# A change to a kernel

A Trainium2 kernel in Tile. Each change is traced through the code before it is run; then its result is given, and at the end why.

## The inputs

From the reference program:

~~~python
D_MODEL = 1024
BATCH = 1
SEQ = 256
DEPTH = 1
GRID_W = 64
N_MEM = 256
EPS = 1e-6
ATT_HEADS = 8
ATT_KV_HEADS = 2
ATT_HEAD_DIM = 64
ATT_WIDTH = ATT_HEADS * ATT_HEAD_DIM
KV_WIDTH = ATT_KV_HEADS * ATT_HEAD_DIM
ROPE_THETA = 10000.0
Q_BLOCK = 128
SGU_GROUPS = 4
SGU_WIDTH = 512
SGU_GROUP_CH = SGU_WIDTH // SGU_GROUPS
SGU_CHUNK = 128
IN_COLS = ATT_WIDTH + 2 * KV_WIDTH + 2 * SGU_WIDTH + 2 * D_MODEL
X_HEADS = 4
X_HEAD_DIM = 128
X_WIDTH = X_HEADS * X_HEAD_DIM
N_GROUPS = 4
EXPERTS_PER_GROUP = 4
N_EXPERTS = N_GROUPS * EXPERTS_PER_GROUP
TOP_K = 2
D_EXPERT = 512
DEPTH_2 = 2
N_MIXERS = 4
HEADS_PER_GROUP = 4
GROUP_WIDTH = D_MODEL // N_MIXERS
HD = GROUP_WIDTH // HEADS_PER_GROUP
MIX_WIDTH = N_MIXERS * GROUP_WIDTH
NSA_HEADS = HEADS_PER_GROUP
NSA_CMP_LEN = 32
NSA_CMP_STRIDE = 16
NSA_CMP_HIDDEN = 4 * HD
NSA_SEL_LEN = 64
NSA_TOPK = 16
NSA_WINDOW = 512
DIFF_HEADS = HEADS_PER_GROUP
DIFF_QK_DIM = HD // 2
DIFF_V_DIM = HD
GLA_HEADS = HEADS_PER_GROUP
HG_DK = HD
def setup_inputs(seed=0):
    out = dict(first_inputs(seed))
    for name, value in second_inputs(seed + 1).items():
        if name != "x":
            out[name + "_2"] = value
    return out
def setup_inputs(seed=0):
    import zlib
    import numpy as np
    out = dict(_drawn_inputs(seed))
    spreads = {}
    factors = {'nsa_qk_gain_2': 3.591,
     'diff_qk_gain_2': 3.562,
     'gla_norm_2': 2.947,
     'hgrn_norm_2': 3.634,
     'ple_norm_2': 19.249,
     'diff_lambda_2': 2.776,
     'diff_norm_2': 4.055}
    for name, (base, spread) in spreads.items():
        noise = np.random.default_rng([zlib.crc32(name.encode()), seed]).standard_normal(out[name].shape)
        drawn = base * np.exp(spread * noise) if base else spread * noise
        out[name] = __import__('jax').numpy.asarray(drawn.astype(out[name].dtype))
    for name, factor in factors.items():
        out[name] = (out[name] * factor).astype(out[name].dtype)
    return out
~~~

## The kernel

This version passes the check below. Parts that the changes do not touch are left out, as marked.

~~~python
import math
from contextlib import ExitStack, contextmanager
from functools import partial
from types import SimpleNamespace
import numpy as np
import concourse.bass as bass
import concourse.tile as tile
from concourse import mybir
from concourse._compat import with_exitstack
F32 = mybir.dt.float32
F32R = mybir.dt.float32r
BF16 = mybir.dt.bfloat16
I32 = mybir.dt.int32
# ... lines 14 to 16 left out
AX = mybir.AxisListType
PSUM = bass.MemoryType.PSUM
S = 256
# ... lines 20 to 25 left out
def _rows(w, rows):
    k, n = w.shape
    return w.reshape(k // (128 * rows), rows, 128, n).transpose(0, 2, 1, 3)
def _gcol(g):
    return g.reshape(-1, 128).T
def _constants():
    f = np.float32
    r = np.arange(128)
    c = {}
    c["ident"] = np.eye(128, dtype=f)
    c["fold32"] = np.eye(32, dtype=f)[r % 32]
    ones = np.concatenate([r[:, None] < r[None, :], np.ones((128, 128), bool)], 1)
    c["before"] = np.where(ones, np.uint16(0x3F80), np.uint16(0)).view(f)
    c["uincl"] = (r[:, None] <= r[None, :]).astype(f)
# ... lines 40 to 46 stand in the diff
        m = same & ((r[:, None] // lv) % 2 == 0) & ((r[None, :] // lv) % 2 == 1)
        c[f"lev{lv}"] = m.astype(f)[:, (r // lv) % 2 == 1]
    rows = S // 64
    row_ids = np.repeat(np.arange(rows), 64).astype(f)
    col_ids = np.tile(np.arange(64), rows).astype(f)
    inv = (f(10000.0) ** (-np.arange(16, dtype=f) / f(16))).astype(f)
    ang = np.concatenate([row_ids[:, None] * inv, col_ids[:, None] * inv], -1).astype(f)
    cc, ss = np.cos(ang), np.sin(ang)
    c["cos"] = np.repeat(cc, 2, 1).reshape(2, 128, 64).transpose(1, 0, 2).reshape(128, 128)
    sg = np.stack([-ss, ss], -1).reshape(S, 64)
    c["sin"] = sg.reshape(2, 128, 64).transpose(1, 0, 2).reshape(128, 128)
    n = np.arange(15)
    ok = (n[None, :] * 16 + 31) <= np.arange(S)[:, None]
    okp = np.zeros((2, 128, 16), f)
    okp[:, :, :15] = ok.reshape(2, 128, 15)
    c["cmpok"] = okp.transpose(1, 0, 2).reshape(128, 32)
    bb = np.full((2, 128, 16), NEG, f)
    bb[:, :, :15] = np.where(ok, f(0), f(NEG)).reshape(2, 128, 15)
# ... lines 65 to 84 left out
_ORDER1 = (
    "mn ck0 ck1 cv0 cv1 xn q0 q1 q2 tb ro v0 v1 ln u0 u1 tq h0 h1 g0 h2 h3 g1 h4 h5 g2 h6 h7 g3 s0 s1 "
# ... lines 87 to 91 left out
MIX1 = dict(t8=3, t4=5, g8=2, e4=4, early=("rows", "qk", "sq", "w_sT", "v", "k_z", "g8", "e4", "tmp2"))
MIX2 = dict(t8=3, g3=3, g2=2, f4=2, qn=1, early=("at", "g3", "ld", "zg", "zh", "gqt", "gkt", "gb", "k2", "vsw", "nk_t", "nq_t", "hid", "cbl", "hv", "sm"))
_QPERM = np.concatenate([np.arange(h * 64, h * 64 + 64) for p in range(4) for h in (p, p + 4)])
def _layout(i):
    a = {}
    cat = np.concatenate
    a["x"] = i["x"].reshape(2, 128, D).transpose(1, 0, 2)
    a["mem"] = i["mem"].reshape(2, 128, D).transpose(1, 0, 2)
    a["consts"] = cat([np.asarray(v, np.float32) for v in _CONSTS.values()], 1)
# ... lines 101 to 108 left out
    q, k, v, su, sv, ga, gb = np.split(w, [512, 640, 768, 1280, 1792, 2816], axis=1)
# ... lines 110 to 118 left out
    gu = np.stack([i["w_gate"][0], i["w_up"][0]], 1).reshape(16, 2, 2, 4, 128, 512)
    a["w_gu1"] = gu.transpose(0, 1, 2, 4, 3, 5)
    a["w_d1"] = i["w_down"][0].reshape(16, 4, 128, 2, 512).transpose(0, 3, 2, 1, 4)
    for l in range(2):
        off = np.cumsum([0] + _IN2)
        w = i["w_in_2"][l]
        (nq, kc, vc, ks, vs, kw, vw, ng, dq, dk, dv, gq, gk, gv, glr, gog, rq, rf, ri, rog) = (
            w[:, a0:a1] for a0, a1 in zip(off[:-1], off[1:]))
# ... lines 127 to 133 left out
        a[f"gc_{l}"] = np.stack([np.tile(g[0], 2), np.tile(g[2], 2), np.tile(g[3], 2), np.tile(g[1], 2),
                                 np.tile(dg[0], 4), np.tile(dg[1], 4)], 1)
        a[f"norms_{l}"] = cat([np.tile(i["diff_norm_2"][l], 4), np.tile(i["gla_norm_2"][l], 4),
                               np.tile(i["hgrn_norm_2"][l], 4)]).reshape(1, -1)
# ... lines 138 to 147 left out
    gu = np.stack([i["moe_w_gate_2"][0], i["moe_w_up_2"][0]], 1).reshape(8, 2, 2, 4, 128, 7, 512)
    a["w_gu2"] = gu.transpose(0, 5, 1, 2, 4, 3, 6)
    a["w_d2"] = i["moe_w_down_2"][0].reshape(8, 7, 2, 2, 128, D).transpose(0, 1, 2, 4, 3, 5)
    a["lb"] = i["hgrn_lb_logits_2"].reshape(1, 512)
    return {k: np.ascontiguousarray(v) for k, v in a.items()}
# ... lines 153 to 161 left out
        self.early, self.first, self.rest = early, first, rest
    def tile(self, shape, dt, name, tag=None, **k):
        return (self.first if (tag or name) in self.early else self.rest).tile(shape, dt, name=name, tag=tag or name, **k)
class _Prog:
    def __init__(self, ctx, tc, io, dump):
        self.tc, self.nc, self.io, self.dump_to = tc, tc.nc, io, dump
# ... lines 168 to 174 left out
        self.ahead, self.once = [], []
        self.rs_ins = None
        self.sp = None
# ... lines 178 to 181 left out
        self.psC = _Banks(*ones)
        self.psD, self.psL = _Banks(pairs[0]), _Banks(pairs[1])
        self.psG = _Banks(ones[0], pairs[2], ones[1], pairs[2])
        self.psS, self.psO = _Banks(pairs[2], pairs[2], ones[0]), _Banks(ones[1])
        self.consts = self.cp.tile([128, _CW], F32, name="consts")
        self.ident = self.c("ident")
        self.x = self.cp.tile([128, 2, D], F32, name="xres")
        self.ss = self.cp.tile([128, 2, 4], F32, name="ss_x")
        self.ss_n, self.gates = 0, []
        self.side = []
# ... lines 192 to 198 left out
        self.mm_ins = None
# ... lines 200 to 203 left out
    def phase(self, name, hl, raw=0, early=(), whole=False, **counts):
        self.counts = counts
        with ExitStack() as ctx:
            pool = lambda n, bufs: ctx.enter_context(self.tc.tile_pool(name=name + n, bufs=bufs))
            first, dead = self.raws, early and pool("_e", 2)
# ... lines 209 to 218 left out
        self.sp = None
    def c(self, name):
        o, w = _COFF[name]
        return self.consts[:, o:o + w]
# ... lines 223 to 226 left out
        return self.sp.tile([128, 2048], dt, name=name, tag="t8", bufs=self.counts["t8"])
# ... lines 228 to 230 left out
        return self.sp.tile(shape, dt, name=name, tag=tag, bufs=self.counts[tag])
    def bank(self, pool, name):
        return pool.take(name)
    def load(self, ap, cols=2048):
        if self.ahead:
            return self.ahead.pop(0)
        if self.turn_of == len(self.raws) and self.once:
            w = self.once.pop(0)
            self.nc.sync.dma_start(w[:, :cols], ap)
            return w
        w = self.raws[self.turn_of % len(self.raws)].tile([128, 2048], F32, name="raw")
        self.turn_of += 1
        self.nc.sync.dma_start(w[:, :cols], ap)
        return w
# ... lines 245 to 260 left out
    def split(self, src):
# ... lines 262 to 268 left out
        lo = nc.vector.tensor_tensor(wl, src, wh.bitcast(F32), op=ALU.subtract)
# ... lines 270 to 273 left out
    def weights(self, ap, kt):
# ... lines 275 to 279 left out
        def at(k, c0=0, c1=cols):
# ... lines 281 to 283 left out
    def later(self, chunks, do):
        self.late.append([chunks, do])
    def run_late(self, whole=False):
        due, self.late = self.late, []
        for n, do in due:
            if whole or n <= 1:
                for ins in do():
                    self.behind((ins,), (self.last_split[0 if ins.ins.engine == mybir.EngineType.Activation else 1],))
            else:
                self.late.append([n - 1, do])
    def behind(self, ins, last):
        for i, to in zip(ins, last):
            if not to:
                continue
            self.tc.add_manual_dep(i.ins, to.ins.name, mybir.DependencyInfo(
                mybir.DependencyClass.NoSync, mybir.DependencyReason.DATA), reason="issue order")
# ... lines 300 to 303 left out
        self.mm_ins = nc.tensor.matmul(out, lhs[0], rhs[0], start=False, stop=last)
    def warm(self, n):
        ps = self.bank(self.psC, "ps_w")
        for _ in range(n):
            ins = self.nc.tensor.matmul(ps, self.still, self.still[:, None, :].to_broadcast([128, 4, 128]), start=True, stop=True)
# ... lines 309 to 315 left out
    def rsqrt(self, dst, src, mul, add, n, pool=False):
# ... lines 317 to 330 left out
    def zero(self, t, to=0.0):
        self.behind((self.nc.gpsimd.memset(t, to),), (self.rs_ins,))
    def squares(self, c, n, ts=(0, 1)):
        w = D // n
        for t in ts:
            ins = self.nc.scalar.activation(self.junk[:, :w], self.x[:, t, c * w:(c + 1) * w], AF.Square,
# ... lines 337 to 343 left out
    def scale_by(self, x, rs):
        nc = self.nc
        xs = self.t8("xs").rearrange("p (t d) -> p t d", t=2)
        for c in range(2):
            sl = slice(c * 512, (c + 1) * 512)
# ... lines 349 to 369 left out
    def split_evac(self, hi, lo, src, scale=None):
        nc = self.nc
        if scale is None:
            return nc.scalar.copy(hi, src), nc.vector.tensor_tensor(lo, src, hi.bitcast(F32), op=ALU.subtract)
        return (nc.scalar.activation(hi, src, AF.Identity, scale=scale),
                nc.vector.scalar_tensor_tensor(lo, src, scale, hi.bitcast(F32), op0=ALU.mult, op1=ALU.subtract))
    def transposed(self, xs, gain, pool=None, tag="t8"):
# ... lines 377 to 379 left out
        for k2 in range(4):
# ... lines 381 to 385 left out
            for k in range(2):
                kk = 2 * k2 + k
                ins = self.split_evac(hi[:, kk], lo[:, kk], ps[:, k], gain[:, kk:kk + 1])
        self.gates, self.tr_ins = [()] * 2 + [ins] * 8, ins
        return hi, lo
    def part_out(self, w, ps, xt, k0, n, g, first, last):
# ... lines 392 to 396 left out
        if last:
            xs = self.x[:, :, g * 256:(g + 1) * 256]
            nc.vector.tensor_tensor(xs, xs, ps, op=ALU.add)
            self.squares(g, 4)
    def turned(self, src, name, pool):
        ps = self.bank(pool, name).rearrange("p (c t) -> p c t", c=2)
        for c in range(2):
            for t in range(2):
                self.nc.tensor.transpose(ps[:, c, t * 128:(t + 1) * 128], src(c, t), self.ident)
        return ps
# ... lines 407 to 410 left out
        nc.vector.tensor_reduce(mx, sc, axis=AX.X, op=ALU.max, negate=True)
# ... lines 412 to 417 left out
        ps = self.turned(lambda c, t: pr[:, t, c * 128:(c + 1) * 128], "ps_p", self.psS)
# ... lines 419 to 422 left out
        nc, io = self.nc, self.io
# ... lines 424 to 631 left out
        steps = dict(mn=mem_norm, xn=norm, ln=unit_norm, tb=tables, ro=rotate, tq=turn_qk, cn=cross_norm)
# ... lines 633 to 644 left out
        nc, io = self.nc, self.io
# ... lines 646 to 649 left out
        nc, io = self.nc, self.io
# ... lines 651 to 659 left out
        lg = self.bank(self.psB, "ps_lg")[:, :2 * n].rearrange("p (t n) -> p t n", t=2)
# ... lines 661 to 669 left out
    def small(self, name, *shape):
        return self.sp.tile([128, *shape], F32, name=name, bufs=1)
    def fill(self, n=1):
        for _ in range(n):
            if self.side:
                self.side.pop(0)()
    def before(self, v):
        nc = self.nc
        m, n = v.shape[1:]
        gt, eq, r = self.small("bf_gt", m, n, n), self.small("bf_eq", m, n, n), self.small("bf_r", m, n)
        sh = [128, m, n, n]
        other, own = v[:, :, None, :].to_broadcast(sh), v[:, :, :, None].to_broadcast(sh)
        lower = self.c("lower").rearrange("p (e o) -> p e o", o=8)[:, None, :n, :n].to_broadcast(sh)
        nc.vector.tensor_tensor(eq, other, own, op=ALU.is_equal)
        nc.vector.tensor_tensor(gt, other, own, op=ALU.is_gt)
        nc.vector.tensor_tensor(eq, eq, lower, op=ALU.mult)
        nc.vector.tensor_tensor(gt, gt, eq, op=ALU.add)
        nc.vector.tensor_reduce(r, gt, axis=AX.X, op=ALU.add)
        return r
# ... lines 689 to 691 left out
        nc.vector.tensor_reduce(m, v, axis=AX.X, op=ALU.max)
# ... lines 693 to 697 left out
        self.nc.vector.tensor_reduce(r, e, axis=AX.X, op=ALU.add)
        self.nc.vector.reciprocal(r, r)
        return r
    def top2(self, v, n, mask):
        nc = self.nc
        e = self.exps("top", v, n)
        nc.vector.tensor_tensor(e, e, mask, op=ALU.mult)
        nc.vector.tensor_tensor(e, e, self.shares("top_s", e, n)[:, :, None].to_broadcast([128, 2, n]), op=ALU.mult)
        return e
    def ranks(self, mask, n):
        nc = self.nc
        ps = self.bank(self.psC, "ps_rk")[:, :2 * n].rearrange("p (t n) -> p t n", t=2)
        before = self.c("before").bitcast(BF16)
# ... lines 711 to 713 left out
        rk = self.small("ranks", 2, n)
# ... lines 715 to 726 left out
        def low(t, c, last=None):
            sl = slice(c * 512, (c + 1) * 512)
            ins = nc.vector.scalar_tensor_tensor(l[:, t, sl], self.x[:, t, sl], rs[:, t:t + 1], h[:, t, sl].bitcast(F32),
                                                 op0=ALU.mult, op1=ALU.subtract)
            self.behind((ins,), (last,))
            return ins
        return (h, l), low, hi
    def gate_splits(self, rows, low, ev):
        self.last_ev = ev[7]
        self.gates = [(rows, low), (rows, ev[0][1]), (rows, ev[2][1]), (ev[1][0], ev[4][1]), (ev[4][0], ev[6][1]), ev[7]]
    def tokens_of(self, mask, n):
        ps = self.bank(self.psC, "ps_ct")[:, :n]
        for t in range(2):
            self.nc.tensor.matmul(ps, self.c("before").bitcast(BF16)[:, 128:], mask[:, t], start=t == 0, stop=t == 1)
        return ps
# ... lines 742 to 744 left out
        nc.vector.tensor_reduce(m, cnt, axis=AX.X, op=ALU.max)
        f = self.sp.tile([128, 1], I32, name="flag", bufs=1)
# ... lines 747 to 751 left out
        nc.vector.scalar_tensor_tensor(over, past[0], past[1], comb, op0=ALU.is_gt, op1=ALU.mult)
        some = nc.values_load(flag[0:1, 0:1])
        raws, self.raws, ahead, self.ahead = self.raws, [r for r in self.raws if r not in (self.base, self.hls[0])], self.ahead, []
# ... lines 755 to 800 left out
        self.raws, self.ahead = raws, ahead
# ... lines 802 to 806 left out
        nc, io = self.nc, self.io
        gain = self.gcols[:, 3]
        rs = self.rstd_x()
        self.once = [self.t8("x_t")]
        ps = self.logits(gain, self.w_r[0], 20, self.once[0])
        lg = self.small("lg", 2, 20)
        for t in range(2):
            nc.vector.scalar_tensor_tensor(lg[:, t], ps[:, t], rs[:, t:t + 1], self.b_r, op0=ALU.mult, op1=ALU.add)
        parts, low, rows = self.split_rows(rs)
        low(0, 0), low(0, 1)
        r = self.before(lg.rearrange("p t (s n) -> p (t s) n", n=4)).rearrange("p (t s) n -> p t s n", t=2)
        sh = [128, 2, 4, 4]
        sel = self.small("sel", 2, 4)
        selb = sel[:, :, :, None].to_broadcast(sh)
        mask = self.sp.tile([128, 2, 16], BF16, name="mask", bufs=1)
        groups = lambda a: a.rearrange("p t (g e) -> p t g e", g=4)
# ... lines 823 to 826 left out
        rk = self.ranks(mask, 16)
# ... lines 828 to 834 left out
        comb = self.small("comb", 2, 16)
# ... lines 836 to 838 left out
        st = {}
        def places(g):
            oh = self.sp.tile([128, 2, 4, 64], F32R, name="oh")
            for t in range(2):
                nc.vector.tensor_tensor(oh[:, t], self.c("slots")[:, None, :64].to_broadcast([128, 4, 64]),
                                        rk[:, t, 4 * g:4 * g + 4, None].to_broadcast([128, 4, 64]), op=ALU.is_equal)
            st["oh", g] = oh
            st["xe", g] = self.t8("xe").rearrange("p (k e s) -> p k e s", k=8, e=4)
        def gather(g, k):
            oh, xe = st["oh", g], st["xe", g]
            ps = self.bank(self.psC if g else self.psG, "ps_ga")[:, :256].rearrange("p (e s) -> p e s", e=4)
            for n, (t, h) in enumerate((t, h) for t in range(2) for h in range(2)):
                nc.tensor.matmul(ps, parts[h][:, t, k * 128:(k + 1) * 128], oh[:, t], start=n == 0, stop=n == 3)
            if k % 2:
                nc.vector.tensor_scalar(xe[:, k], ps, gain[:, k:k + 1], None, op0=ALU.mult)
            else:
                nc.scalar.activation(xe[:, k], ps, AF.Identity, scale=gain[:, k:k + 1])
# ... lines 856 to 862 left out
            oht = self.sp.tile([128, 256], F32R, name="oht", bufs=3)
            cw = self.sp.tile([128, 1], F32, name="cw", bufs=3)
# ... lines 865 to 869 left out
        def products(ps, xs, aps, first=True, last=True):
            ws = [self.load_halves(ap) for ap in aps]
            for k in range(4):
                for b in range(2):
                    nc.tensor.matmul(ps[64 * b:64 * b + 64], xs(k, b), ws[b][k // 2][:, k % 2 * 512:(k % 2 + 1) * 512],
                                     start=first and k == 0, stop=last and k == 3)
# ... lines 876 to 891 left out
            ht = self.sp.tile([128, 4, 128], F32, name="ht")
# ... lines 893 to 906 left out
                        self.mm_ins = nc.tensor.matmul(y[2 * t + c], st["oht", j][0][:, t * 128:(t + 1) * 128], o,
                                                       start=j + n == 0, stop=j == 7 and n == 1)
# ... lines 909 to 912 left out
        flag = self.overflow_flag(self.tokens_of(mask, 16), 64)
# ... lines 914 to 963 left out
        xs = self.scale_by(x, rq)
# ... lines 965 to 981 left out
    def mixer2(self, l):
        nc, io = self.nc, self.io
        one = lambda name, *shape: self.sp.tile([128, *shape], F32, name=name, bufs=1)
        rows = one("rows2", _R2W)
# ... lines 986 to 994 left out
        pos = one("pos", 2, 16)
# ... lines 996 to 1012 left out
        turned = partial(self.turned, pool=self.psS)
# ... lines 1014 to 1075 left out
        def narrow():
            w = self.weights(io[f"w_sm_{l}"], 8)
            ps = self.bank(self.psD, "ps_sm").rearrange("p (m t) -> p m t", m=2)
            self.proj_t(ps[:, 0], w, 0, xt, 8)
            for k in range(8):
                self.mm3(ps[:28, 1], w(k, 128, 156), [a[:, k, :] for a in xt], k == 0, k == 7)
            v.k2 = one("k2", 2, 256)
            for j in range(2):
                nc.vector.tensor_copy(v.k2[:64, j], ps[64 * j:64 * j + 64, 0])
                nc.scalar.copy(v.k2[64:, j, :255], ps[64 * j:64 * j + 64, 0, 1:])
            v.sm = self.sp.tile([28, 256], F32, name="sm", bufs=1)
            nc.vector.tensor_copy(v.sm, ps[:28, 1])
# ... lines 1088 to 1192 left out
        def to_mix(c2):
# ... lines 1194 to 1201 left out
            sl = slice(2 * c2, 2 * c2 + 2)
            self.split_evac(v.mix[0][:, sl], v.mix[1][:, sl], ps)
        def out(g, m):
# ... lines 1205 to 1208 left out
            w, bank, parts, n = v.out[g]
# ... lines 1210 to 1213 left out
        steps = dict(si=sparse_in, sn=sparse_norm, dn=diff_norm, dv=diff_v, nr=narrow, gi=gate_in, ga=gates, qk=linear_qk,
# ... lines 1215 to 1228 left out
    def linear_attention(self, qt, kt, b):
        nc = self.nc
        at = self.sp.tile([128, 8, 3, 128], F32, name="at", tag="at", bufs=1)
        zs, xk = [], []
        for _ in range(2):
# ... lines 1234 to 1241 left out
        def fill_z(z, e, lv, first=False):
            sl = slice(0, lv) if first else slice(lv, 2 * lv)
            part = lambda a: a.rearrange("p c (n s) -> p c n s", s=2 * lv)[:, :, :, sl]
            place = lambda a: a.rearrange("p c i (m s) -> p c (i m) s", s=min(lv, 64))
            if lv == 128:
                part = lambda a: a[:, :, 128:].rearrange("p c (m s) -> p c m s", s=64)
# ... lines 1248 to 1268 left out
        turn = [0]
        def level(lv, vv=None, out=None):
# ... lines 1271 to 1313 left out
            sh = [128, 8, 64 // lv, lv]
            if lv < 32:
                mask = self.c(f"lev{lv}").rearrange("p (n s) -> p n s", s=lv)[:, None].to_broadcast(sh).bitcast(U32)
# ... lines 1317 to 1326 left out
    def compressed(self, l, k2, pos, cw2, gc, q_t, ng, out):
        nc, io = self.nc, self.io
        ps = self.bank(self.psD, "ps_ch").rearrange("p (j c) -> p j c", j=2)
# ... lines 1330 to 1346 left out
        ps = self.bank(self.psD, "ps_cht")[:, :128].rearrange("p (j c n) -> p j c n", j=2, c=2)
# ... lines 1348 to 1354 left out
        for c in range(2):
            sh = [128, 4, 15]
            nc.vector.scalar_tensor_tensor(hv[:, c, :, :15], th[:, 1, c, None].to_broadcast(sh), 1.0,
                                           ps[:, 1, c, None, :15].to_broadcast(sh), op0=ALU.add, op1=ALU.mult)
        ps = self.bank(self.psD, "ps_cc")
# ... lines 1360 to 1376 left out
        ps = self.bank(self.psD, "ps_kct")
# ... lines 1378 to 1384 left out
        ps = self.bank(self.psD, "ps_cs")[:, :128].rearrange("p (t h n) -> p t h n", t=2, h=4)
# ... lines 1386 to 1391 left out
        nc.vector.tensor_reduce(mx, s3, axis=AX.X, op=ALU.max)
        nc.vector.tensor_tensor(s3, s3, mx[:, :, None].to_broadcast([128, 8, 15]), op=ALU.subtract)
        nc.scalar.activation(s3, s3, AF.Exp)
        nc.vector.tensor_reduce(mx, s3, axis=AX.X, op=ALU.add)
# ... lines 1396 to 1403 left out
        ps = self.bank(self.psD, "ps_pc")
# ... lines 1405 to 1408 left out
        ps = self.bank(self.psD, "ps_co").rearrange("p (c t) -> p c t", c=2)
# ... lines 1410 to 1451 left out
    def diff_head(self, l, q_t, k_t, lam):
# ... lines 1453 to 1463 left out
        def head(h):
# ... lines 1465 to 1467 left out
            for c in range(2):
                g = 2 * h + c
                u, r = g // 4, slice(32 * (g % 4), 32 * (g % 4) + 32)
# ... lines 1471 to 1477 left out
                for t in range(2):
                    sl = slice(t * 128, t * 128 + 128 * (t + 1))
                    m = mx[:, 2 * c + t:2 * c + t + 1]
                    nc.vector.tensor_reduce(m, sc[:, sl], axis=AX.X, op=ALU.max, negate=True)
                    nc.scalar.activation(pr[:, sl], sc[:, sl], AF.Exp, bias=m, accum_out=sm[:, 2 * c + t:2 * c + t + 1])
                prs.append(pr)
# ... lines 1484 to 1486 left out
            for c in range(2):
# ... lines 1488 to 1491 left out
                for n in range(3):
                    nc.tensor.transpose(ps[:, n], p[:, n * 128:(n + 1) * 128], self.ident)
                nc.scalar.copy(pts[:, c], ps[:, :3])
            return pts
        return head
    def ple_rows(self, l):
        nc, io = self.nc, self.io
        p = self.load(io[f"p_t_{l}"].rearrange("p k t -> p (k t)"), 512)
# ... lines 1500 to 1502 left out
        for t in range(2):
            for c in range(2):
# ... lines 1505 to 1508 left out
                nc.scalar.copy(pp[:, t, c * 512:(c + 1) * 512], ps)
        return pp
    def ple(self, l, pp=None):
# ... lines 1512 to 1514 left out
        xs = self.rms_x()
        pp = pp or self.ple_rows(l)
        xt = self.transposed(xs, self.gcols[:, 6 + 3 * l])
        for g in range(4):
# ... lines 1519 to 1522 left out
            sl = slice(g * 256, (g + 1) * 256)
            th = self.sp.tile([128, 2, 256], F32, name="ple_th")
            nc.scalar.activation(th, ps, AF.Tanh, scale=0.5)
            nc.vector.scalar_tensor_tensor(th, th, 1.0, pp[:, :, sl], op0=ALU.add, op1=ALU.mult)
            nc.vector.scalar_tensor_tensor(self.x[:, :, sl], th, 0.5, self.x[:, :, sl], op0=ALU.mult, op1=ALU.add)
            if l == 0:
                self.squares(g, 4)
            else:
                nc.sync.dma_start(self.out[:, :, sl], self.x[:, :, sl])
        self.dump(f"h{l}c", self.x)
    def ffn(self):
        nc, io = self.nc, self.io
        xs = self.rms_x()
        pp = self.ple_rows(0)
        xt = self.transposed(xs, self.gcols[:, 5])
        y = [self.bank(self.psA, "ps_fy") for _ in range(4)]
        for j in range(14):
# ... lines 1540 to 1542 left out
            hl = self.sp.tile([128, 2, 256], F32R, name="ffl")
            for m in range(2):
# ... lines 1545 to 1548 left out
                nc.scalar.activation(sg, ps[:, 0], AF.Silu)
                nc.vector.tensor_tensor(sg, sg, ps[:, 1], op=ALU.mult)
                nc.scalar.copy(hh[:, m], sg)
                nc.vector.tensor_tensor(hl[:, m], sg, hh[:, m].bitcast(F32), op=ALU.subtract)
            wd = self.weights(io["w_fd"][j], 2)
            for k in range(2):
                for t in range(2):
                    for c in range(2):
                        self.mm3(y[2 * t + c], [a[:, k, t * 128:(t + 1) * 128] for a in (hh, hl)],
                                 wd(k, c * 512, (c + 1) * 512), j + k == 0, j == 13 and k == 1)
        for t in range(2):
            for c in range(2):
                xs = self.x[:, t, c * 512:(c + 1) * 512]
                nc.vector.tensor_tensor(xs, xs, y[2 * t + c], op=ALU.add)
                self.squares(c, 2, (t,))
        self.dump("h0b", self.x)
        return pp
    def moe2(self):
        nc, io = self.nc, self.io
        gain = self.gcols[:, 8]
        rs = self.rstd_x()
        self.once = [self.t8("once"), self.t8("x_t")]
        ps = self.logits(gain, self.w_r[1], 8, self.once[1])
        lg = self.small("lg", 2, 8)
        nc.vector.tensor_tensor(lg, ps, rs[:, :, None].to_broadcast([128, 2, 8]), op=ALU.mult)
        parts, low, rows = self.split_rows(rs)
# ... lines 1575 to 1712 stand in the diff
                ins = nc.tensor.transpose(ps[:, k * 128:(k + 1) * 128], h[:, k * 128:(k + 1) * 128], self.ident)
                self.behind((ins,), (self.mm_ins,))
            return ps
        def up(n):
            p, f = divmod(n, 7)
            xe = st["xe", p]
            h = self.sp.tile([128, 512], F32, name="he", bufs=1)
            for a in range(2):
                for c in range(2):
                    w = self.weights(of("w_gu2", p, f, a, c), 4)
                    if c == 0:
                        ps = self.bank(self.psD, "ps_gu")
                    for k in range(4):
                        self.mm3(ps, [x[:, 4 * c + k] for x in xe], w(k), c + k == 0, c == 1 and k == 3)
                    if 2 * a + c == 1:
                        turn_h(n - 1)
                    elif 2 * a + c == 3 and turns:
                        turns.pop(0)()
                    else:
                        self.fill()
                if a == 0:
                    self.later(ahead - 1, lambda ps=ps: (nc.scalar.activation(h, ps, AF.Silu),))
                else:
                    self.later(ahead - 1, lambda ps=ps: (nc.vector.tensor_tensor(h, h, ps, op=ALU.mult),))
            st["h", n] = h
        def turn_h(n):
# ... lines 1739 to 1745 stand in the diff
            p, f = divmod(n, 7)
            if f == 0:
                st["yd", p] = [self.bank(self.psB, "ps_yd") for _ in range(2)]
            yd, ht = st["yd", p], st["ht", n]
            for c in range(2):
                w = self.weights(of("w_d2", p, f, c), 2)
                for k in range(2):
                    for i in range(2):
                        self.mm3(yd[i], [x[:, 2 * c + k] for x in ht], w(k, i * 512, (i + 1) * 512),
                                 f + c + k == 0, f == 6 and c + k == 2)
                if c == 0:
# ... lines 1757 to 1802 stand in the diff
                    places(g)
                    self.side += [partial(gather, g, k) for k in range(8)]
                up(n)
            else:
                self.run_late(True)
                turn_h(n - 1)
# ... lines 1809 to 1826 stand in the diff
@with_exitstack
def tile_two_blocks(ctx, tc, io, out, dump=None, start=None):
    p = _Prog(ctx, tc, io, dump)
    p.out = out
    def block1():
        with p.phase("mix1", 1, **MIX1):
            p.mixer1()
        with p.phase("moe1", 0, raw=6, whole=True, t8=3):
            p.moe1()
    def layer0():
        with p.phase("mix2_0", 0, **MIX2):
            p.first_norm = not start
# ... lines 1839 to 1856 left out
def kernel(**inputs):
# ... lines 1858 to 1862 left out
    for name, a in _layout({k: np.asarray(v) for k, v in inputs.items()}).items():
# ... lines 1864 to 1870 left out
~~~

## The check

Each version is built for the chip and then run in the instruction-level simulator with its race detector on. The run must end, and the outputs must be finite and agree with the reference within bounds. A version can fail by a data race, a semaphore race, a deadlock, NaN or inf, wrong values, a read of memory that it has not written, or a refusal by the build. The simulator fills memory that was never written with NaN and refuses most reads of bytes that still belong to an earlier tile. Tile gives a tile its slot at its first write; tiles of one tag take their slots in the order in which the code first writes them, while other ready work may be reordered; a deadlock over slots is found when the kernel is built. The race detector takes semaphore waits and drains, with what follows from them, as order. Queue order serves between TensorE's matmuls and transposes, except in the row-tile case below; on another engine it does not order a compute instruction's write after an earlier compute instruction's read, whatever the distance. It also counts as data races, when nothing orders them, two engines on one PSUM bank and 32-partition quadrant, reads included; two matmuls from different row tiles of one tiling mode into one bank and quadrant; and two Pool instructions in which different Q7 cores both read or both write the same 16 partitions, the cores being counted from each operand's start partition. A wait on an engine's compute instruction covers its earlier compute instructions. Most reads of SBUF or PSUM bytes last written under another tensor's name are refused, padding included.

## Change 1, to the kernel above

~~~diff
--- before.py
+++ after.py
@@ -40,7 +40,6 @@
     c["causal"] = np.where(r[None, :] <= r[:, None], f(0), f(NEG))
     c["slots"] = np.broadcast_to(np.arange(128, dtype=f) - 1000, (128, 128))
     c["place"] = np.broadcast_to(np.arange(8, dtype=f), (128, 8))
-    c["ahead"] = np.broadcast_to(np.where(np.arange(8) == 0, f(1000), f(0)), (128, 8))
     c["lower"] = np.broadcast_to(np.tri(8, k=-1, dtype=f).reshape(1, 64), (128, 64))
     for lv in (1, 2, 4, 8, 16):
         same = (r[:, None] // (2 * lv)) == (r[None, :] // (2 * lv))
@@ -1575,138 +1574,126 @@
         low(0, 0), low(0, 1)
         mask = self.sp.tile([128, 2, 8], BF16, name="mask", bufs=1)
         ins = nc.vector.tensor_scalar(mask, self.before(lg), 1.5, None, op0=ALU.is_lt)
-        low(1, 0, ins)
+        st = {}
+        cnt = self.small("cnt8", 8)
+        nc.vector.tensor_copy(cnt, self.tokens_of(mask, 8))
+        place, pos = self.c("place"), self.before(cnt[:, None, :])[:, 0]
+        hot, tmp = self.small("hot", 8, 8), self.small("hot_t", 2, 8, 8)
+        sh = [128, 8, 8]
+        nc.vector.tensor_tensor(hot, pos[:, None, :].to_broadcast(sh), place[:, :, None].to_broadcast(sh), op=ALU.is_equal)
+        nc.vector.tensor_tensor(tmp[:, 0], hot, place[:, None, :].to_broadcast(sh), op=ALU.mult)
+        wide = self.small("wide", 8)
+        nc.vector.tensor_reduce(wide, tmp[:, 0], axis=AX.X, op=ALU.add)
+        idx = self.sp.tile([128, 8], I32, name="idx", bufs=1)
+        last = nc.vector.tensor_copy(idx, wide)
+        def in_order(name, a):
+            o = self.small(name, 2, 8)
+            for t in range(2):
+                ins = nc.vector.tensor_tensor(tmp[:, t], hot, a[:, t, None, :].to_broadcast(sh), op=ALU.mult)
+                self.behind((ins,), (last,))
+            nc.vector.tensor_reduce(o, tmp, axis=AX.X, op=ALU.add)
+            return o
         rk = self.ranks(mask, 8)
-        comb = self.top2(lg, 8, mask)
-        st = {}
-        def order():
-            cnt = self.tokens_of(mask, 8)
-            place, c8 = self.c("place"), self.small("cnt8", 8)
-            nc.vector.tensor_tensor(c8, cnt, self.c("ahead"), op=ALU.add)
-            pos = self.before(c8[:, None, :])[:, 0]
-            hot, tmp = self.small("hot", 8, 8), self.small("hot_t", 2, 8, 8)
-            sh = [128, 8, 8]
-            nc.vector.tensor_tensor(hot, pos[:, None, :].to_broadcast(sh), place[:, :, None].to_broadcast(sh), op=ALU.is_equal)
-            nc.vector.tensor_tensor(tmp[:, 0], hot, place[:, None, :].to_broadcast(sh), op=ALU.mult)
-            idx = self.sp.tile([128, 8], I32, name="idx", bufs=1)
-            wide = self.small("wide", 8)
-            nc.vector.tensor_reduce(wide, tmp[:, 0], axis=AX.X, op=ALU.add)
-            nc.vector.tensor_copy(idx, wide)
-            for n, a in (("rk_o", rk), ("comb_o", comb)):
-                o = self.small(n, 2, 8)
-                for t in range(2):
-                    nc.vector.tensor_tensor(tmp[:, t], hot, a[:, t, None, :].to_broadcast(sh), op=ALU.mult)
-                nc.vector.tensor_reduce(o, tmp, axis=AX.X, op=ALU.add)
-                st[n] = o
-            nc.vector.tensor_scalar(wide, pos, 5.5, 64.0, op0=ALU.is_lt, op1=ALU.mult)
+        low(1, 0, last)
+        rk_o = in_order("rk_o", rk)
+        def weigh():
+            st["comb"] = comb = self.top2(lg, 8, mask)
+            st["comb_o"] = in_order("comb_o", comb)
+            nc.vector.tensor_scalar(wide, pos, 4.5, 64.0, op0=ALU.is_lt, op1=ALU.mult)
             past = self.small("past", 2, 8)
             nc.vector.tensor_tensor(past, rk, wide[:, None, :].to_broadcast([128, 2, 8]), op=ALU.subtract)
             nc.vector.tensor_tensor(wide, cnt, wide, op=ALU.subtract)
             st["past"] = past
             st["flag"] = self.overflow_flag(wide, 64)
-            st["idx"] = idx
-        def load_order():
-            _, e = nc.values_load_multi_w_load_instructions(st["idx"][0:1, :], engines=(mybir.EngineType.SP,), min_val=0, max_val=7)
-            st["e"] = e
+        _, expert = nc.values_load_multi_w_load_instructions(idx[0:1, :], engines=(mybir.EngineType.SP,), min_val=0, max_val=7)
         def of(name, p, *i):
-            if p == 0:
-                return io[name][(0, *i)]
-            return io[name][(bass.ds(st["e"][p], 1), *i)].rearrange("o p k c -> (o p) k c")
-        groups = dict(f=(0, 1, 128), p=(6, 2, 64), a=(1, 2, 128), b=(3, 2, 128), c=(5, 1, 128))
+            return io[name][(bass.ds(expert[p], 1), *i)].rearrange("o p k c -> (o p) k c")
+        groups = dict(a=(0, 2, 128), n=(5, 3, 64), b=(2, 2, 128), c=(4, 1, 128))
         def places(g):
             p, n, w = groups[g]
-            oh = self.sp.tile([128, 2, n, w], F32R, name="oh", tag="ohp" if g == "p" else "oh", bufs=1)
-            r = rk if g == "f" else st["rk_o"]
+            oh = self.sp.tile([128, 2, n, w], F32R, name="oh", tag="oh", bufs=1)
             ins = nc.vector.tensor_tensor(oh, self.c("slots")[:, None, None, :w].to_broadcast([128, 2, n, w]),
-                                          r[:, :, p:p + n, None].to_broadcast([128, 2, n, w]), op=ALU.is_equal)
-            if g != "f":
-                self.behind((ins,), self.last_ev[1:])
+                                          rk_o[:, :, p:p + n, None].to_broadcast([128, 2, n, w]), op=ALU.is_equal)
             st["oh", g] = oh
-            if g == "p":
-                st["xe", 6] = self.sp.tile([128, 8, 128], F32, name="xp", bufs=1)
+            if g == "n":
+                st["xn"] = self.sp.tile([128, 8, 3, 64], F32, name="xn", bufs=1)
                 return ins
             for i in range(n):
-                st["oh", p + i] = oh[:, :, i]
                 xe = self.t8("xe", F32R)
                 st["xe", p + i] = [xe[:, h * 1024:(h + 1) * 1024].rearrange("p (k s) -> p k s", k=8) for h in range(2)]
             return ins
         def gather(g, k):
             p, n, w = groups[g]
             oh = st["oh", g].rearrange("p t e s -> p t (e s)")
-            ps = self.bank(self.psG if g == "f" else self.psC, "ps_ga")[:, :n * w]
+            first = g in "an"
+            ps = self.bank(self.psG if first else self.psC, "ps_ga")[:, :n * w]
             for i, (t, h) in enumerate((t, h) for t in range(2) for h in range(2)):
                 ins = nc.tensor.matmul(ps, parts[h][:, t, k * 128:(k + 1) * 128], oh[:, t], start=i == 0, stop=i == 3)
-                if g != "f":
+                if not first:
                     self.behind((ins,), (self.mm_ins,))
             def empty():
-                if g == "p":
-                    return nc.scalar.activation(st["xe", 6][:, k], ps, AF.Identity, scale=gain[:, k:k + 1]),
+                if g == "n":
+                    return nc.scalar.activation(st["xn"][:, k].rearrange("p e s -> p (e s)"), ps, AF.Identity, scale=gain[:, k:k + 1]),
                 ins = ()
                 for i in range(n):
                     xe = st["xe", p + i]
                     ins += self.split_evac(xe[0][:, k], xe[1][:, k], ps[:, i * 128:(i + 1) * 128], gain[:, k:k + 1])
                 return ins
-            if g == "f":
+            if first:
                 return empty()
             self.later(1, empty)
         def turn(p):
+            n = 1 if p < 5 else 2
+            oh = self.sp.tile([128, 2, n, 128 // n], F32, name="oh1", bufs=1)
+            w = 128 // n
+            nc.vector.tensor_tensor(oh, self.c("slots")[:, None, None, :w].to_broadcast([128, 2, n, w]),
+                                    rk_o[:, :, p, None, None].to_broadcast([128, 2, n, w]), op=ALU.is_equal)
             ps = self.bank(self.psC, "ps_oh")
             for t in range(2):
-                nc.tensor.transpose(ps[:, t * 128:(t + 1) * 128], st["oh", p][:, t].bitcast(F32), self.ident)
-            oht = self.sp.tile([128, 256], F32R, name="oht", bufs=1)
-            nc.scalar.copy(oht, ps[:, :256])
-            st["oht", p] = oht
-        def turn_narrow():
-            oh = st["oh", "p"].rearrange("p t e s -> p t (e s)").bitcast(F32)
-            ps = self.bank(self.psC, "ps_oh")
-            for t in range(2):
-                nc.tensor.transpose(ps[:, t * 128:(t + 1) * 128], oh[:, t], self.ident)
-            for t in range(2):
-                nc.tensor.matmul(ps[:, 256:258], oh[:, t], st["comb_o"][:, t, 6:8], start=t == 0, stop=t == 1)
-            oht = self.sp.tile([128, 256], F32R, name="ohtn", bufs=1)
-            cw = self.small("cw", 1)
-            nc.scalar.copy(oht, ps[:, :256])
+                nc.tensor.transpose(ps[:, t * 128:(t + 1) * 128], oh[:, t].rearrange("p n s -> p (n s)"), self.ident)
+            if n == 1:
+                st["oht", p] = oht = self.sp.tile([128, 256], F32R, name="oht", bufs=1)
+                nc.scalar.copy(oht, ps[:, :256])
+                return
             for b in range(2):
                 r = slice(64 * b, 64 * b + 64)
-                nc.scalar.copy(cw[r], ps[r, 256 + b:257 + b])
-            st["oht", 6] = oht, cw
-        def products(out, xs, kt, aps, first, last):
-            ws = [self.load(ap.rearrange("p k c -> p (k c)")) for ap in aps]
-            n = 4 // kt
-            for k in range(kt):
-                for i in range(n):
-                    for b in range(2):
-                        sl = slice(64 * b, 64 * b + 64)
-                        ins = nc.tensor.matmul(out[i][sl], xs(k, sl), ws[b][:, (n * k + i) * 512:(n * k + i + 1) * 512],
-                                               start=first and k == 0, stop=last and k == kt - 1)
-                        self.behind((ins,), (self.mm_ins,))
-                        self.mm_ins = ins
-        def narrow(f, part):
+                nc.scalar.copy(ohn[r, b], ps[r, :256])
+        def products(out, xs, ws, first, last):
+            for k, (x, w) in enumerate(zip(xs, ws)):
+                for b in range(2):
+                    ins = nc.tensor.matmul(out[64 * b:64 * b + 64], x, w[b], start=first and k == 0, stop=last and k + 1 == len(xs))
+                    self.behind((ins,), (self.mm_ins,))
+                    self.mm_ins = ins
+        def narrow(m):
             both = range(2)
-            if part < 2:
+            if m > 0:
+                j, f = divmod(m - 1, 7)
+                if f == 0:
+                    st["yn"] = self.bank(self.psL, "ps_yn")
+                for c in both:
+                    w = self.load(of("w_d2", 5 + j, f, c).rearrange("p k c -> p (k c)"))
+                    products(st["yn"], [st["htn"][:, 2 * c + k] for k in both],
+                             [[w[:, (2 * k + b) * 512:(2 * k + b + 1) * 512] for b in both] for k in both],
+                             f + c == 0, f == 6 and c == 1)
+                if f == 6:
+                    finish(5 + j, [st["yn"]])
+            if m < 21:
+                j, f = divmod(m, 7)
+                if f == 2:
+                    self.side.append(partial(turn, 5 + j))
                 ps = self.bank(self.psD, "ps_gn")
                 for c in both:
-                    products([ps], lambda k, sl: st["xe", 6][:, 4 * c + k, sl], 4,
-                             [of("w_gu2", 6 + b, f, part, c) for b in both], c == 0, c == 1)
-                if part == 0:
-                    st["hn"] = self.sp.tile([128, 512], F32, name="hn", bufs=1)
-                    self.later(ahead, lambda: (nc.scalar.activation(st["hn"], ps, AF.Silu),))
-                    return
-                hn = st["hn"]
-                self.later(ahead, lambda: (nc.vector.tensor_tensor(hn, hn, ps, op=ALU.mult),))
-                turns.append(turn_hn)
-                return
-            if f == 0:
-                st["yd", 6] = [self.bank(self.psL, "ps_yn") for _ in both]
-            for c in both:
-                products(st["yd", 6], lambda k, sl: st["htn"][:, 2 * c + k, sl], 2,
-                         [of("w_d2", 6 + b, f, c) for b in both], f + c == 0, f == 6 and c == 1)
-            if f == 6:
-                finish(6, st["yd", 6], st["oht", 6][1])
-        def turn_hn():
-            ps = turned(st["hn"])
-            htn = st["htn"] = self.sp.tile([128, 4, 128], F32, name="htn", tag="hn", bufs=1)
-            self.later(ahead - 1, lambda: (nc.scalar.copy(htn.rearrange("p k s -> p (k s)"), ps),))
+                    w = [self.load(of("w_gu2", 5 + j, f, a, c).rearrange("p k c -> p (k c)")) for a in both]
+                    products(ps, [st["xn"][:, 4 * c + k, j] for k in range(4)],
+                             [[w[b][:, k * 512:(k + 1) * 512] for b in both] for k in range(4)], c == 0, c == 1)
+                hn = self.sp.tile([128, 512], F32, name="hn", bufs=1)
+                self.later(ahead, lambda: (nc.scalar.copy(hn, ps),))
+                turns.append(partial(turn_hn, hn))
+        def turn_hn(hn):
+            ps = turned(hn).rearrange("p (k b s) -> p k b s", k=4, b=2)
+            htn = st["htn"] = self.sp.tile([128, 4, 64], F32, name="htn", bufs=1)
+            self.later(ahead - 1, lambda: (nc.scalar.activation(htn, ps[:, :, 0], AF.Silu),
+                                           nc.vector.tensor_tensor(htn, htn, ps[:, :, 1], op=ALU.mult)))
         def turned(h):
             ps = self.bank(self.psC, "ps_ht")
             for k in range(4):
@@ -1739,7 +1726,7 @@
             if n < 0:
                 return
             ps = turned(st["h", n])
-            ht = [self.sp.tile([128, 4, 128], F32R, name="ht" + i) for i in "hl"]
+            ht = [self.sp.tile([128, 4, 128], F32R, name="ht" + i, bufs=1) for i in "hl"]
             self.later(ahead - 1, lambda: self.split_evac(*(t.rearrange("p k s -> p (k s)") for t in ht), ps))
             st["ht", n] = ht
         def down(n):
@@ -1757,46 +1744,47 @@
                     self.fill()
             if f == 6:
                 finish(p, yd)
-        def finish(p, yd, scale=None):
+        def finish(p, yd):
             st["o", p] = []
-            for c in range(2):
+            def empty(y):
                 o = [self.sp.tile([128, 512], F32R, name="oe" + i, tag="oe", bufs=3) for i in "hl"]
-                self.later(1 + c, lambda o=o, y=yd[c]: self.split_evac(o[0], o[1], y, scale))
                 st["o", p].append(o)
+                return self.split_evac(o[0], o[1], y)
+            for c, y in enumerate(yd):
+                self.later(1 + c, partial(empty, y))
             self.side += [partial(scatter, p, c, t) for c in range(2) for t in range(2)]
         def scatter(p, c, t):
             ps = self.bank(self.psC, "ps_sc")
-            oht = st["oht", p][0] if p == 6 else st["oht", p]
+            if len(st["o", p]) <= (c if p < 5 else 0):
+                self.run_late(True)
+            oht, o = (st["oht", p], st["o", p][c]) if p < 5 else (ohn[:, c], st["o", p][0])
             for i in range(2):
-                ins = nc.tensor.matmul(ps, oht[:, t * 128:(t + 1) * 128], st["o", p][c][i], start=i == 0, stop=i == 1)
+                ins = nc.tensor.matmul(ps, oht[:, t * 128:(t + 1) * 128], o[i], start=i == 0, stop=i == 1)
                 self.behind((ins,), (self.mm_ins,))
                 self.mm_ins = ins
             xo = self.x[:, t, c * 512:(c + 1) * 512]
-            def empty():
-                if p == 6:
-                    return nc.vector.tensor_tensor(xo, xo, ps, op=ALU.add),
-                w = comb[:, t, 0:1] if p == 0 else st["comb_o"][:, t, p:p + 1]
-                return nc.vector.scalar_tensor_tensor(xo, ps, w, xo, op0=ALU.mult, op1=ALU.add),
-            if p == 5:
+            empty = lambda: (nc.vector.scalar_tensor_tensor(xo, ps, st["comb_o"][:, t, p:p + 1], xo, op0=ALU.mult, op1=ALU.add),)
+            if p == 4:
                 st["last"] = *empty(), self.squares(c, 2, (t,))
             else:
                 self.later(1, empty)
         turns, ahead = [], len(self.hl) // 2
-        thirds = {round(2 + 1.85 * i): divmod(i, 3) for i in range(21)}
-        self.gate_splits(rows, low(1, 1, places("f")), [gather("f", k) for k in range(8)])
-        order()
-        at = {(0, 3): "a", (2, 3): "b", (4, 3): "c"}
-        for n in range(43):
-            if n == 1:
-                load_order()
-                places("p")
-                self.side += [partial(gather, "p", k) for k in range(8)]
-            if n < 42:
+        steps = {int(1 + 1.55 * m): m for m in range(22)}
+        low(1, 1, places("a"))
+        ev = [gather("a", k) for k in range(8)]
+        places("n")
+        evn = [gather("n", k) for k in range(8)]
+        self.gates = [(evn[7][0], ev[7][3])]
+        ohn = self.sp.tile([128, 2, 256], F32R, name="ohn", bufs=1)
+        nc.gpsimd.memset(ohn.bitcast(F32), 0.0)
+        at = {(1, 2): "b", (3, 2): "c"}
+        for n in range(36):
+            if n < 35:
                 p, f = divmod(n, 7)
-                if f == 2:
+                if n == 1:
+                    weigh()
+                if f == 4:
                     self.side.append(partial(turn, p))
-                if n == 5:
-                    self.side.append(turn_narrow)
                 if (p, f) in at:
                     self.fill(99)
                     g = at[p, f]
@@ -1809,18 +1797,15 @@
                 self.run_late(True)
             if n > 0:
                 down(n - 1)
-            if n in thirds:
-                if thirds[n] == (0, 0):
-                    self.fill(99)
-                    self.run_late(True)
-                narrow(*thirds[n])
+            if n in steps:
+                narrow(steps[n])
         self.run_late(True)
         self.fill(99)
         add, sq = st["last"]
         self.gates = [(), (sq, add), (sq, add)]
         flat = lambda a: a.rearrange("p k c -> p (k c)")
         self.load_ahead(flat(io["p_t_1"]), flat(io["w_pp_1"]), flat(io["w_ple_1"][0]), flat(io["w_ple_1"][1]))
-        self.overflow(st["flag"], parts, gain, comb, (st["past"], 64 - 1000.5), 8, 7,
+        self.overflow(st["flag"], parts, gain, st["comb"], (st["past"], 64 - 1000.5), 8, 7,
                       lambda e, f, a, c: io["w_gu2"][bass.ds(e, 1), f, a, c].rearrange("o p k c -> (o p) (k c)"),
                       lambda e, f, c: io["w_d2"][bass.ds(e, 1), f, c].rearrange("o p k c -> (o p) (k c)"))
         self.dump("h1b", self.x)
~~~

### Trace

1. The hunks in order.
 - Constants: column block `ahead` leaves `consts`.
 - Routing: counts, order, `idx`, `rk_o` and the SP registers come before the loop. `weigh` computes `comb`, `comb_o`, `past` and `flag` at n = 1.
 - `groups`: five wide experts (a, b, c) and three narrow ones (n). New tile `xn` [128,8,3,64]; tag `ohp` goes.
 - `turn` rebuilds one-hots in `oh1`. Narrow experts fill `ohn` [128,2,256].
 - `products`, `narrow`, `turn_hn`: `ps_gn` holds gate in rows 0-63 and up in 64-127; `htn` is [128,4,64].
 - `ht` gets `bufs=1`. `finish` creates its `oe` tiles late, and `scatter` may call `run_late(True)`.
 - Main loop: 36 trips, `steps` places 22 narrow calls, `ohn` is zeroed by Pool.

2. Is `c("ahead")` still read? The only printed reader was `c8`, which is removed. `self.ahead` is a list. The eight columns leave offsets multiples of 4 bytes.

3. Routing values. `cnt` copies token counts from PSUM to SBUF. `before` adds `gt` and `eq*lower`, so ties break by index and `pos` is a permutation of 0..7. `hot[q,e] = pos[e]==q`; `wide[q]` sums `e*hot`, an integer 0..7, and `idx` is its cast. `rk_o[t,q]` picks the rank of the expert at place q.
 Is `wide` overwritten too soon? `idx` reads it first; `weigh` rewrites it later, and Tile tracks that write-after-read. `pos` is a view of `bf_r`; no later printed `before` call in this routine takes that slot before `weigh`.
 The limit `4.5` gives 64 extra slots to places 0-4, matching five 128-wide and three 64-wide experts. `cnt - wide` against 64 matches too.

4. Gathers. For `a`: columns n*w = 2*128 = 256. For `n`: 3*64 = 192. Both fit one bank of 512. `ev[7]` has four instructions (ACT, DVE, ACT, DVE), so `ev[7][3]` is DVE; `evn[7]` is a one-tuple with an ACT instruction. `gates` therefore pairs ACT and DVE as `behind` zips them. The `oh` slot of `a` is re-written for `n` only after the eight gathers of `a` read it, a dependency that Tile records. Group order covers 0,1 / 2,3 / 4 and 5,6,7.

5. Narrow step numbers. int(1+1.55m): m=0 to 7 give 1, 2, 4, 5, 7, 8, 10, 11; m=14 gives 22; m=20 gives 32; m=21 gives 33. No two collide, and all are below 36.
 Trip m=0: `ps[0:64]` takes gate weights and `ps[64:128]` up weights, over c=0,1 and k=0..3, start at c=0,k=0. The two halves are different quadrants, so the `first_mm` of one leaves the other's bits alone, as the Trainium skill's PSUM page says for quadrants.
 `turned(hn)` gives [128, 4, 2, 64]: b=0 is gate, b=1 is up. ACT writes `htn` with Silu of gate, then DVE multiplies by up; DVE reads `htn`, so it waits on ACT, and their reads of the same bank do not overlap.
 Down: `htn[:, 2c+k]` is hidden block 2c+k, which matches `w_d2` reshaped (2,2,128,D). Half b receives output columns b*512.

6. Is `htn` written in the code before narrow(m+1) reads it? The tightest case is a gap of one: narrow(20) at 32, then up(33) pops `turn_hn` at its fourth product, then down(32) calls `weights` twice, then narrow(21). The old `thirds` had the same gap: m=16, a part 1, at 32 and m=17, a part 2, at 33. The delay counts are unchanged (`ahead`, `ahead-1`), so the same number of `weights` calls lies between. Where `run_late` is called is left out, but the spacing is no tighter.

7. `ohn`. Memset zeroes all 128 x 2 x 256 words. `turn(5)` builds two equal 64-column one-hots, so the transpose repeats the 64 slots in rows 0-63 and 64-127. Copies fill `ohn[0:64,0]` and `ohn[64:128,1]`; the rest stays zero. `scatter` with c uses `ohn[:, c]`, so only half c of `yn` contributes, and `yn` holds columns c there. Zero times the other half is finite.
 Memset through a `bitcast(F32)` writes the same tile name; Pool touches SBUF only. Pool to ACT order comes from Tile. turn(6), queued at m=9 (n=13), stands behind scatters of 5 queued at n=11 in the FIFO `side`.

8. Late `oe` tiles. At scatter(p,1,t), `len(st["o",p]) <= 1` triggers `run_late(True)`; for p=5 the test is against 0. So the index exists before use. Three slots serve four tiles of a wide expert: c=1's second tile waits for the scatters of c=0, which precede those of c=1. For 2 at n=21 and 6 at n=22, the 2's scatters are first in `side`. No cycle is formed.

9. Are updates of `x` lost at the end? Four scatters of 7 are queued at n=33. up(34) has three fills, since `turns` is empty, and down(33) has at least one. That consumes four if the backlog is empty; the last group of eight was queued at n=23 and finish(3) at n=28, so it is. Their `later(1)` adds run in n=35's `run_late(True)` at the latest. Scatters of 4 come after, and `squares` follows their immediate add.

10. `ht` with one buffer: ht(n-1) is last read by down(n-1) in trip n; its successor is written in trip n+1. Closes. Space: `xn` adds 2048 over `xp`, `ohn` and `oh1` add 3072, a separate `htn` adds 1024, while `ohp`, `ohtn` and a buffer of each `ht` leave. Growth is small.

11. Slots of tag `t8`. Code order of first writes was `x_t`, xe0, `once`, xe1, xe2. Now it is `x_t`, xe0, xe1, `once`. `once` is loaded before `x_t` is reloaded, both by SP. With three slots, `once` would wait on `x_t`; with four it does not. The count for this phase is left out. Later, xe1, xe2, xe3 live together is three, as xe0-2 were. Printed lines do not decide this.

12. Forecast. Index, value and order checks close. The riskiest new access is the scatter through `ohn`, closed by `nc.gpsimd.memset(ohn.bitcast(F32), 0.0)`. The remaining doubt is a slot deadlock in `t8` from two early `xe` tiles, which no printed line establishes. A pass is the likelier result.

Verdict before the run: it passes the check (chance of passing: 66 in 100).

### Result

The version passed the check. It also gave the right result on a Trainium2 chip.

## Why change 1 passed

A near version read memory that it had not written, or went out of bounds:

~~~text
RuntimeError: Attempt to read data for sbuf tensor oeh_15351 (id: 2193) accessed memory that's potentially conflicting with
  - oel_15125 (line 163, id: 2147)
~~~

From that version to this one:

~~~diff
--- before.py
+++ after.py
@@ -1747,11 +1747,15 @@
         def finish(p, yd):
             st["o", p] = []
+            def empty(y):
+                o = [self.sp.tile([128, 512], F32R, name="oe" + i, tag="oe", bufs=3) for i in "hl"]
+                st["o", p].append(o)
+                return self.split_evac(o[0], o[1], y)
             for c, y in enumerate(yd):
-                o = [self.sp.tile([128, 512], F32R, name="oe" + i, tag="oe", bufs=3) for i in "hl"]
-                self.later(1 + c, lambda o=o, y=y: self.split_evac(o[0], o[1], y))
-                st["o", p].append(o)
+                self.later(1 + c, partial(empty, y))
             self.side += [partial(scatter, p, c, t) for c in range(2) for t in range(2)]
         def scatter(p, c, t):
             ps = self.bank(self.psC, "ps_sc")
+            if len(st["o", p]) <= (c if p < 5 else 0):
+                self.run_late(True)
             oht, o = (st["oht", p], st["o", p][c]) if p < 5 else (ohn[:, c], st["o", p][0])
             for i in range(2):
~~~

The place where this version could break most easily is a scatter that is written in the code before the copy that fills its `oe` tiles. Narrow step m=14 falls on n=22, since int(1 + 1.55 * 14) is 22. It calls `finish(5 + j, [st["yn"]])` for p=6. That queues the copy by `self.later(1 + c, partial(empty, y))` and four scatters on `side`. Trip 23 is (3, 2), which is in `at`, so it starts with `self.fill(99)`, before any `weights` call of that trip. Without the guard, the scatters would come while the copy is still waiting, and `st["o", p][0]` would not exist yet.

The near version made its `oe` tiles in `finish` and had no guard. A scatter could then read a tile that no earlier instruction had written. Its slot comes only at the first write, so the bytes still belong to another tile. The message says this: `oeh_15351` was read where `oel_15125` lies. That this pair is place 6 and an earlier expert is likely; the message does not name them.

Here `empty` makes and appends the tiles when it writes them, so the length of `st["o", p]` counts written pairs. `if len(st["o", p]) <= (c if p < 5 else 0):` then calls `self.run_late(True)` before the read. The slot rule is stated with the check, and the order comes from the code.

The trace in hindsight. Step 8 decided it: it quoted the length test and `run_late(True)`, and even placed 6 at n=22. It treated the line as making the index exist, and did not follow `self.fill(99)` at n=23, the trip that needs the guard.

Step 7 is false in "turn(6), queued at m=9 (n=13)": int(1 + 1.55 * 9) is 14. The order it argues still holds, because 14 is after 11.

Step 12 is false in holding that the memset of `ohn` closes the risk of that scatter: the near run failed on a read of an `oe` tile, the scatter's other operand.

Step 11 rested on the left-out `t8` count and left-out loads; the result settles that no slot deadlock arises. Step 6 rested partly on left-out `run_late` calls, and step 9 on an assumed empty backlog.

To carry over. When evacuations and their readers sit in separate deferred queues, find each trip where the readers are flushed at once, and check that the write has been issued in the code by then.
